# A change to a kernel

A Trainium2 kernel in raw Bass. Each change is traced through the code before it is run; then its result is given, and at the end why.

## The inputs

From the reference program:

~~~python
D_MODEL = 1024
BATCH = 1
SEQ = 256
DEPTH = 2
HEAD_DIM = 64
ROPE_DIM = HEAD_DIM // 4
NOPE_DIM = HEAD_DIM - ROPE_DIM
ROPE_THETA = 500000.0
N_HEADS_A = (3 * D_MODEL // 8) // HEAD_DIM
A_WIDTH = N_HEADS_A * HEAD_DIM
KV_LATENT = D_MODEL // 8
N_IDX_HEADS = 4
IDX_DIM = 64
IDX_ROPE_DIM = IDX_DIM // 4
TOPK_MAX = 256
N_POOL_GROUPS = 4
POOL_WINDOWS = (2, 4, 8, 16)
POOL_WIDTH = D_MODEL // 4
POOL_GROUP_DIM = POOL_WIDTH // N_POOL_GROUPS
N_HEADS_C = (D_MODEL // 4) // HEAD_DIM
C_WIDTH = N_HEADS_C * HEAD_DIM
N_BRANCHES = 3
IN_SIZES = (A_WIDTH, KV_LATENT, ROPE_DIM, N_IDX_HEADS * IDX_DIM, IDX_DIM, N_IDX_HEADS,
            POOL_WIDTH, C_WIDTH, C_WIDTH, C_WIDTH, N_BRANCHES * D_MODEL)
IN_WIDTH = sum(IN_SIZES)
Q_BLOCK = 128
N_SUPER = 4
D_FF = 2816
N_EXPERTS = 8
TOP_K = 2
D_FF_EXPERT = D_FF // TOP_K
RMS_EPS = 1e-6
N_DENSE = (DEPTH + 1) // 2
N_MOE = DEPTH // 2
kernel_name = "hybrid_dsa_pool_stickbreak_moe_block"
_drawn_inputs = setup_inputs
def setup_inputs(seed: int = 0) -> dict:
    key = jax.random.key(seed)
    ks = jax.random.split(key, 22)
    f32 = jnp.float32
    def nrm(k, shape, fan_in):
        return jax.random.normal(k, shape, f32) * fan_in ** -0.5
    return {
        "x": jax.random.normal(ks[0], (BATCH, SEQ, D_MODEL), f32),
        "c": jax.random.normal(ks[1], (BATCH, D_MODEL), f32),
        "positions": jnp.broadcast_to(jnp.arange(SEQ, dtype=jnp.int32), (BATCH, SEQ)),
        "w_ada": nrm(ks[2], (DEPTH, D_MODEL, 6 * D_MODEL), D_MODEL),
        "b_ada": 0.02 * jax.random.normal(ks[3], (DEPTH, 6 * D_MODEL), f32),
        "norm_gains": 1.0 + 0.05 * jax.random.normal(ks[4], (DEPTH, 4, D_MODEL), f32),
        "w_in": nrm(ks[5], (DEPTH, D_MODEL, IN_WIDTH), D_MODEL),
        "g_kv_latent": 1.0 + 0.05 * jax.random.normal(ks[6], (DEPTH, KV_LATENT), f32),
        "w_uk": nrm(ks[7], (DEPTH, KV_LATENT, NOPE_DIM), KV_LATENT),
        "w_uv": nrm(ks[8], (DEPTH, KV_LATENT, HEAD_DIM), KV_LATENT),
        "w_pool": nrm(ks[9], (DEPTH, N_POOL_GROUPS, POOL_GROUP_DIM, POOL_GROUP_DIM), POOL_GROUP_DIM),
        "pool_scale": 1.0 + 0.1 * jax.random.normal(ks[10], (DEPTH, POOL_WIDTH), f32),
        "w_br_a": nrm(ks[11], (DEPTH, A_WIDTH, D_MODEL), A_WIDTH),
        "w_br_b": nrm(ks[12], (DEPTH, POOL_WIDTH, D_MODEL), POOL_WIDTH),
        "w_br_c": nrm(ks[13], (DEPTH, C_WIDTH, D_MODEL), C_WIDTH),
        "w_out": nrm(ks[14], (DEPTH, D_MODEL, D_MODEL), D_MODEL),
        "w_gate_dense": nrm(ks[15], (N_DENSE, D_MODEL, D_FF), D_MODEL),
        "w_up_dense": nrm(ks[16], (N_DENSE, D_MODEL, D_FF), D_MODEL),
        "w_down_dense": nrm(ks[17], (N_DENSE, D_FF, D_MODEL), D_FF),
        "w_router": nrm(ks[18], (N_MOE, D_MODEL, N_EXPERTS), D_MODEL),
        "w_gate_moe": nrm(ks[19], (N_MOE, N_EXPERTS, D_MODEL, D_FF_EXPERT), D_MODEL),
        "w_up_moe": nrm(ks[20], (N_MOE, N_EXPERTS, D_MODEL, D_FF_EXPERT), D_MODEL),
        "w_down_moe": nrm(ks[21], (N_MOE, N_EXPERTS, D_FF_EXPERT, D_MODEL), D_FF_EXPERT),
    }
def setup_inputs(seed=0):
    import zlib
    import numpy as np
    out = dict(_drawn_inputs(seed))
    spreads = {}
    factors = {}
    for name, (base, spread) in spreads.items():
        noise = np.random.default_rng([zlib.crc32(name.encode()), seed]).standard_normal(out[name].shape)
        drawn = base * np.exp(spread * noise) if base else spread * noise
        out[name] = jnp.asarray(drawn.astype(out[name].dtype))
    for name, factor in factors.items():
        out[name] = (out[name] * factor).astype(out[name].dtype)
    return out
~~~

## The kernel

This version passes the check below. Parts that the changes do not touch are left out, as marked.

~~~python
from contextlib import ExitStack
import numpy as np
import concourse.bass as bass
from concourse import mybir
P = 128
F32 = mybir.dt.float32
I32 = mybir.dt.int32
ALU = mybir.AluOpType
ACT = mybir.ActivationFunctionType
AX = mybir.AxisListType
HEAD = 64
ROPE = HEAD // 4
# ... lines 13 to 24 left out
def shape_constants():
    r = np.arange(P)
    row, col = r[:, None], r[None, :]
    parts = {
        "ident": (row == col).astype(np.float32),
        "ones": np.ones((P, P), np.float32),
        "neg_from": -(row >= col).astype(np.float32),
        "neg_ones": -np.ones((P, P), np.float32),
# ... lines 33 to 38 stand in the diff
    for st in range(2):
        s = r[:, None] + P * st
        for g, w in enumerate(WINDOWS):
            inside = (s <= t) & (s > t - w)
            band = np.where(inside, np.float32(1) / np.minimum(t + 1, w).astype(np.float32), np.float32(0))
            parts[f"band{st}{g}"] = (band - (s == t)).astype(np.float32)
    e = np.arange(8)
    parts["earlier8"] = np.broadcast_to((e[None, :] < e[:, None]).astype(np.float32).reshape(1, 64), (P, 64))
# ... lines 47 to 50 left out
    return np.ascontiguousarray(np.concatenate(list(parts.values()), axis=1)), offsets
def build_trunk(nc, x_in, c, positions, w_ada, b_ada, norm_gains, w_in, g_kv_latent, w_uk, w_uv,
                w_pool, pool_scale, w_br_a, w_br_b, w_br_c, w_out, w_gate_dense, w_up_dense,
                w_down_dense, w_router, w_gate_moe, w_up_moe, w_down_moe, consts, const_at, out):
    DEPTH, D, IN_WIDTH = w_in.shape
    T = x_in.shape[1]
    TT = T // P
    KD = D // P
# ... lines 59 to 61 left out
    E, _, FE = w_gate_moe.shape[1:]
    FF = w_gate_dense.shape[2]
# ... lines 64 to 75 left out
    NATW = C_QC
    NS, SLOTW = 9, KD * 256
# ... lines 78 to 81 left out
    F_CHUNKS = [(256 * j, min(256, FE - 256 * j)) for j in range((FE + 255) // 256)]
    FT = FE // P
    UNIT = 3 * len(F_CHUNKS)
    assert UNIT % NS == 0
    DENSE_UNITS = FF // FE
# ... lines 87 to 97 left out
    NCH = len(F_CHUNKS)
# ... lines 99 to 114 left out
    TURNS = UNIT // NS
    KINDS = ("gate", "up", "down")
# ... lines 117 to 121 left out
    def job(bank, *key):
        JOBS.append((key, bank))
    for l in range(DEPTH):
# ... lines 125 to 129 left out
        for j in range(NIN):
# ... lines 131 to 150 left out
            if 11 <= j < 11 + HC:
                job(4 + (j - 11) % 2, "stick", l, j - 11)
        if l == 0:
            for a in ada_beside(NIN - 1):
                job(2 + a % 2, "ada", 0, a)
        for t in range(TT):
            for b in ([4, 5] if t == 0 else [4, 5, 6, 7]):
                job(b, "logit", l, t, b)
            for kt in range(t + 1):
                for b in (0, 1):
                    job(b, "pT", l, t, kt, b)
            job(2, "av", l, t)
        for m in range(4):
            for b in (4, 5, 6):
                job(b, "br", l, m, b)
        for b in range(4):
            job(b, "y", l, b)
        for j in range(4):
# ... lines 169 to 174 stand in the diff
                job(f % 3, "gu", u, f)
                if f == 0 and u > 0:
                    pass
                for a in ADA_AFTER.get(g - 1, ()):
                    job(3, "ada", 1, a)
                if f == FT - 1:
                    for b in range(4):
                        job(4 + b, "down", u, b)
            for a in ADA_AFTER.get(DENSE_UNITS * FT - 1, ()):
                job(3, "ada", 1, a)
# ... lines 185 to 189 left out
    MOE_FIRST = list(seen)
    GU_PER = [len([f for f in range(FT) if f % 3 == b]) for b in range(3)]
    assert HC == 4 and NIN >= 18 and (NADA - 8) % 2 == 0
    ctx = ExitStack()
    with ctx:
        def sb(name, shape, dt=F32):
            return ctx.enter_context(nc.sbuf_tensor(name, shape, dt))
        def sem(name):
            return ctx.enter_context(nc.semaphore(name))
        ps = ctx.enter_context(nc.psum_tensor("ps", [P, 8, 512], F32))
# ... lines 200 to 202 left out
        xn = sb("xn", [P, TT, D])
# ... lines 204 to 207 left out
        hid = big[:, TT * D:TT * D + 2 * T].rearrange("p (b t) -> p b t", b=2)
        sig = big[:, TT * D + 2 * T:TT * D + 4 * T].rearrange("p (b t) -> p b t", b=2)
        gsig = big[:, TT * D + 4 * T:TT * D + 6 * T].rearrange("p (b t) -> p b t", b=2)
# ... lines 211 to 213 left out
        natP = sb("natP", [P, TT, NATW])
        vc = sb("vc", [P, TT, WC])
        qkc = sb("qkc", [P, 4, T])
        trs = sb("trs", [P, 8, P])
        qT = sb("qT", [P, 3, T])
# ... lines 219 to 244 left out
        gcol = sb("gcol", [P, DEPTH, 2, KD])
        modc = sb("modc", [P, DEPTH, 4, KD])
# ... lines 247 to 250 left out
        wroute = sb("wroute", [P, KD, E])
        comb = sb("comb", [P, TT, E])
        ss = sb("ss", [P, DEPTH * 5, TT])
        var = sb("var", [P, DEPTH * 5, TT])
        guess = sb("guess", [P, DEPTH * 5, TT])
        newt = sb("newt", [P, 2, TT])
        rstd = sb("rstd", [P, DEPTH * 5, TT])
        nmax = sb("nmax", [P, DEPTH, TT, HA])
        psum_exp = sb("psum_exp", [P, DEPTH, TT, HA])
        pinv = sb("pinv", [P, DEPTH, TT, HA])
# ... lines 261 to 266 stand in the diff
        ident, ones = const("ident"), const("ones")
        loaded = [sem(f"slot_loaded{i}") for i in range(NS)]
        full = [sem(f"bank_full{i}") for i in range(8)]
        free = [sem(f"bank_emptied{i}") for i in range(8)]
        x_loaded = sem("x_loaded")
# ... lines 272 to 297 left out
        out_used = sem("out_rows_used")
        x_added = sem("x_added")
        acc0 = sem("expert_sum_cleared")
        sig_done = sem("sigmoid_done")
        gate_prod = sem("gate_product")
# ... lines 303 to 308 stand in the diff
        block = ctx.enter_context(nc.Block())
        def slot(key):
            return load_number(key) % NS
        def wait_loaded(eng, key, turn=0):
            n = load_number(key)
            eng.wait_ge(loaded[n % NS], turn * 16 + 16 * (n // NS + 1))
        def wait_full(eng, *key):
            eng.wait_ge(full[BANK[key]], ORD[key] + 1)
        def wait_free(eng, *key):
            if ORD[key]:
                eng.wait_ge(free[BANK[key]], ORD[key])
        def wait_read(eng, *key):
            eng.wait_ge(free[BANK[key]], ORD[key] + 1)
        def bank(*key):
            return ps[:, BANK[key], :]
        def full_of(*key):
            return full[BANK[key]]
        def free_of(*key):
            return free[BANK[key]]
# ... lines 328 to 337 left out
        def wait_released(eng, key):
            kind, l, j = key
            if kind == "ada":
                eng.wait_ge(acc_done, ada_index(l, j) + 1)
            elif kind == "in":
                wait_full(eng, "in", l, j)
            elif kind == "br":
                wait_full(eng, "br", l, 3, (4, 4, 5, 6)[j])
            elif kind == "out":
                if j < 3:
                    eng.wait_ge(out_used, 3 * l + j + 1)
                else:
                    wait_full(eng, "y", l, 3)
            elif kind == "down":
                if j < NCH - 1:
                    eng.wait_ge(down_used, l * (FT - 1) + 2 * j + 2)
                else:
                    wait_full(eng, "down", l, 3)
# ... lines 356 to 366 stand in the diff
            nk = P * (t + 1)
# ... lines 368 to 373 stand in the diff
                small.append((gcol[:, l, n, :], norm_gains[l, 2 * n].rearrange("(k p) -> p k", p=P)))
            small.append((glat[:, l:l + 1], g_kv_latent[l].rearrange("(p a) -> p a", a=1)))
            small.append((pscale[:, l, :], pool_scale[l].rearrange("(k p) -> p k", p=P)))
            small.append((wukv[:, l, 0:NOPE], w_uk[l]))
            small.append((wukv[:, l, NOPE:NOPE + HEAD], w_uv[l]))
# ... lines 379 to 384 left out
        def _(sp):
            def place(s, w, n=KD):
                return ring[:, s, 0:n * w].rearrange("p (k n) -> p k n", k=n)
            def columns(s, matrix, c0, w):
                return sp.dma_start(place(s, w), matrix[:, c0:c0 + w].rearrange("(k p) n -> p k n", p=P))
            def rows(s, matrix, r0, n):
                return sp.dma_start(place(s, D, n), matrix[r0:r0 + n * P, :].rearrange("(k p) n -> p k n", p=P))
            for n, key in enumerate(LOADS):
# ... lines 393 to 395 left out
                kind, l, j = key
# ... lines 397 to 412 left out
            def expert_load(i, e):
                ch, kind = i // 3, KINDS[i % 3]
# ... lines 415 to 434 left out
            for i in range(NS, UNIT):
                wait_released_moe(sp, KINDS[(i - NS) % 3], (i - NS) // 3, E - 1)
# ... lines 437 to 442 left out
        def _(pool):
# ... lines 444 to 450 left out
            def gain_row(l, seg):
                b = GTG[(l, seg)]
                row = norm_gains[l, 1 if seg == 2 else 3]
                pool.dma_start(gtg[:, b, :], row.rearrange("(a n) -> a n", a=1).to_broadcast([P, D])).then_inc(gain_loaded[b], 16)
# ... lines 455 to 475 left out
        def _(pe):
            def mm(o, a, b, start, stop, **kw):
                return pe.matmul(o, a, b, start=start, stop=stop, **kw)
            def w_tile(key, w, n=KD):
                return ring[:, slot(key), 0:n * w].rearrange("p (k n) -> p k n", k=n)
            def half_rows(h):
                return slice(HEAD * (h % 2), HEAD * (h % 2) + HEAD)
            def ada_product(l, a):
# ... lines 484 to 492 left out
                last.then_inc(full_of("ada", l, a), 1)
            def transpose_x(name, l):
                for j in range(4):
# ... lines 496 to 499 left out
                    last.then_inc(full_of(name, l, j), 1)
                for j in range(4):
                    wait_read(pe, name, l, j)
            def transposes(l):
# ... lines 504 to 508 left out
                for n, group in enumerate(groups):
# ... lines 510 to 513 left out
                    last.then_inc(full_of("tr", l, n), 1)
            def indexer(l):
# ... lines 516 to 518 left out
                for t in range(TT):
                    nk = P * (t + 1)
                    for par in range(2):
# ... lines 522 to 525 left out
                        last.then_inc(full_of("idx", l, t, par), 1)
            def latent_and_pool(l):
# ... lines 528 to 530 left out
                last.then_inc(full_of("ukv", l), 1)
# ... lines 532 to 537 left out
                last.then_inc(full_of("pool", l), 1)
# ... lines 539 to 542 left out
                last.then_inc(full_of("kT", l), 1)
# ... lines 544 to 547 left out
                last.then_inc(full_of("yb", l), 1)
            def stick_logits(l, h):
# ... lines 550 to 558 left out
                mm(b[:, T:T + P], ident, const("before"), False, True, skip_group_check=True).then_inc(full_of("stick", l, h), 1)
            def stick_sums(l, h):
# ... lines 561 to 565 left out
                mm(b[:, T:T + P], const("neg_from"), s[:, T:T + P], False, True, skip_group_check=True).then_inc(full_of("stick2", l, h), 1)
            def stick_values(l, h):
# ... lines 568 to 574 left out
                last.then_inc(stick_av if h % 2 == 0 else full_of(*key), 1)
            def softmax_head_products(l, t):
# ... lines 577 to 581 left out
                for i, h in enumerate(LOGIT_ORDER):
# ... lines 583 to 587 left out
                    if ends:
                        last.then_inc(full[b], 1)
                for kt in range(t + 1):
                    for b in (0, 1):
# ... lines 592 to 597 left out
                        last.then_inc(full[b], 1)
# ... lines 599 to 605 left out
                last.then_inc(full_of("av", l, t), 1)
            def unit(name, e, turn):
                moe = name == "moe"
                def down(f):
                    ch, r = f // 2, f % 2
                    if r == 0:
                        wait_loaded(pe, ("down", name, ch), turn)
                    if moe:
                        pe.wait_ge(free[f % 3], e * GU_PER[f % 3] + MOE_FIRST[f % 3] + f // 3 + 1)
                    else:
                        wait_read(pe, "gu", name, f)
                    if f == 0:
                        for b in range(4):
                            if moe:
                                pe.wait_ge(free[4 + b], e + MOE_FIRST[4 + b])
                            else:
                                wait_free(pe, "down", name, b)
                    w = w_tile(("down", name, ch), D, F_CHUNKS[ch][1] // P)
                    for b in range(4):
                        t, half = b // 2, b % 2
                        last = mm(ps[:, 4 + b, :], hid[:, f % 2, t * P:(t + 1) * P],
# ... lines 627 to 633 stand in the diff
                    if r == 0:
                        wait_loaded(pe, ("gate", name, ch), turn)
                        wait_loaded(pe, ("up", name, ch), turn)
                    if moe:
                        pe.wait_ge(free[b], e * GU_PER[b] + MOE_FIRST[b] + f // 3)
                    else:
                        wait_free(pe, "gu", name, f)
                    for half, kind in enumerate(("gate", "up")):
                        w = w_tile((kind, name, ch), F_CHUNKS[ch][1])
                        for k in range(KD):
                            last = mm(ps[:, b, half * T:(half + 1) * T], w[:, k, r * P:(r + 1) * P], hT[:, k, :], k == 0, k == KD - 1)
                    last.then_inc(full[b], 1)
                    if f > 0:
                        down(f - 1)
                    if not moe:
# ... lines 649 to 654 stand in the diff
                    for a in range(8):
                        ada_product(0, a)
                pe.wait_ge(xn_done, 4 * l + 2)
                transpose_x("xT", l)
                for j, (c0, w) in enumerate(W_IN_SLOTS):
                    wait_loaded(pe, ("in", l, j))
                    wait_free(pe, "in", l, j)
                    wt, b = w_tile(("in", l, j), w), bank("in", l, j)
                    for m in range(2):
                        for k in range(KD):
                            if j <= 4 or j == 7:
                                last = mm(b[:, m * 256:m * 256 + w], hT[:, k, m * P:(m + 1) * P], wt[:, k, :], k == 0, k == KD - 1)
                            else:
                                last = mm(b[:, m * T:(m + 1) * T], wt[:, k, m * P:(m + 1) * P], hT[:, k, :], k == 0, k == KD - 1)
                    last.then_inc(full_of("in", l, j), 1)
# ... lines 670 to 698 left out
                for m in range(4):
                    for b, parts in branch.items():
# ... lines 701 to 706 left out
                        last.then_inc(full[b], 1)
                for b in range(4):
                    wait_free(pe, "y", l, b)
                for j in range(4):
                    wait_loaded(pe, ("out", l, j))
                    pe.wait_ge(merged, 4 * l + j + 1)
                    for b in range(4):
                        t, half = b // 2, b % 2
                        for k in range(2):
                            last = mm(ps[:, b, :], hT[:, 2 * j + k, t * P:(t + 1) * P],
                                      w_tile(("out", l, j), D, 2)[:, k, half * 512:(half + 1) * 512],
                                      j == 0 and k == 0, j == 3 and k == 1)
                        if j == 3:
                            last.then_inc(full[b], 1)
# ... lines 721 to 724 left out
                if l == 0:
                    for u in range(DENSE_UNITS):
                        unit(u, u, 0)
                    for a in ADA_AFTER.get(DENSE_UNITS * FT - 1, ()):
                        ada_product(1, a)
                else:
                    wait_free(pe, "route", l)
                    for t in range(TT):
# ... lines 733 to 740 stand in the diff
            def link(ins):
                chain[0] += 1
                ins.then_inc(a_chain, 1)
                act.wait_ge(a_chain, chain[0])
            def squares(n, t, src, junk):
                act.activation(junk, src, ACT.Square, accum_out=ss[:, n, t:t + 1]).then_inc(ss_done, 1)
            def guess_rstd(n):
                act.wait_ge(var_done, n + 1)
                link(act.activation(guess[:, n, :], var[:, n, :], ACT.Ln))
                act.activation(guess[:, n, :], guess[:, n, :], ACT.Exp, scale=-0.5).then_inc(guess_done, 1)
            def modulate(name, l, which):
                for j in (1, 3):
                    wait_full(act, name, l, j)
                    for m in range(2):
                        k = 2 * j + m
                        last = act.activation(hT[:, k, :], bank(name, l, j)[:, m * T:(m + 1) * T], ACT.Identity,
                                              scale=modc[:, l, 2 * which + 1, k:k + 1], bias=modc[:, l, 2 * which, k:k + 1])
                    last.then_inc(free_of(name, l, j), 1)
            def copy_out(key, dst, src, scale=1.0):
                wait_full(act, *key)
                act.activation(dst, src, ACT.Copy, scale=scale).then_inc(free_of(*key), 1)
# ... lines 762 to 764 left out
            act.activation(cond[:, :], c_col[:, :], ACT.Sigmoid).then_inc(cond_sig, 1)
            act.wait_ge(angles, 1)
            act.activation(cs[:, :, :, :], red[:, :, :, :], ACT.Sin).then_inc(tables, 1)
            for l in range(DEPTH):
# ... lines 769 to 778 left out
                for j in range(20):
                    key = ("in", l, j)
                    b = bank(*key)
                    if j < 5:
                        c0, w = W_IN_SLOTS[j]
                        copy_out(key, natP[:, :, c0:c0 + w], pairs(b, w))
                        if j == 1:
                            act.wait_ge(free_of(*key), ORD[key] + 1)
# ... lines 787 to 797 left out
                    if j == 7:
# ... lines 799 to 801 left out
                        act.activation(trs[:, 6:8, :], pairs(bank("tr", l, 1)[:, T:], P, 2, P), ACT.Copy,
                                       scale=glat[:, l:l + 1]).then_inc(free_of("tr", l, 1), 1)
                        copy_out(("tr", l, 2), qT[:, 0:2, :], pairs(bank("tr", l, 2)))
                        copy_out(("tr", l, 3), qT[:, 2, :], bank("tr", l, 3)[:, 0:T])
                    if j == 9:
                        for t in range(TT):
                            nk = P * (t + 1)
                            for par in range(2):
                                wait_full(act, "idx", l, t, par)
                                act.activation(relu_at(t, par), bank("idx", l, t, par)[:, 0:2 * nk], ACT.Relu)\
                                   .then_inc(free_of("idx", l, t, par), 1)
                    if j == 10:
# ... lines 814 to 818 left out
                        act.activation(va[:, :, :], u[:, :, NOPE:NOPE + HEAD], ACT.Copy).then_inc(free_of("ukv", l), 1)
# ... lines 820 to 824 left out
                        last.then_inc(free_of("yb", l), 1)
                    if 12 <= j < 12 + HC:
                        h = j - 12
                        wait_full(act, "stick2", l, h)
                        act.activation(aT[:, h % 2, :], bank("stick2", l, h)[:, 0:384], ACT.Exp).then_inc(free_of("stick2", l, h), 1)
                    if 11 <= j < 11 + HC:
# ... lines 831 to 833 left out
                        act.activation(s, bank("stick", l, h)[:, 0:384], ACT.Abs).then_inc(stick_abs, 1)
                        act.wait_ge(stick_abs, HC * l + h + 1)
                        link(act.activation(s, s, ACT.Exp, scale=-1.0))
                        act.activation(s, s, ACT.Ln, bias=1.0).then_inc(stick_log, 1)
                wait_read(act, "in", l, NIN - 1)
                act.activation(big[:, :], big[:, :], ACT.Sigmoid).then_inc(gates_done, 1)
# ... lines 840 to 849 left out
                for t in range(TT):
                    wait_full(act, "y", l, 2 * t)
                    wait_full(act, "y", l, 2 * t + 1)
                    squares(5 * l + 2, t, ps[:, 2 * t:2 * t + 2, :].rearrange("p a b -> p (a b)"), xn[:, t, :])
                guess_rstd(5 * l + 2)
                for t in range(TT):
                    act.wait_ge(x_added, TT * 2 * l + t + 1)
                    squares(5 * l + 3, t, x[:, t, :], xn[:, t, :])
# ... lines 858 to 861 left out
                if l == 0:
                    for u in range(DENSE_UNITS):
                        for f in range(FT):
                            wait_full(act, "gu", u, f)
                            act.activation(sig[:, f % 2, :], bank("gu", u, f)[:, 0:T], ACT.Sigmoid).then_inc(sig_done, 1)
# ... lines 867 to 877 stand in the diff
                        wait_read(act, "down", DENSE_UNITS - 1, 2 * t + 1)
                    else:
                        act.wait_ge(free[4 + 2 * t], MOE_FIRST[4 + 2 * t] + E)
                        act.wait_ge(free[5 + 2 * t], MOE_FIRST[5 + 2 * t] + E)
                    squares(5 * l + 4, t, yacc[:, t, :], xn[:, t, :])
                guess_rstd(5 * l + 4)
        @block.vector
        def _(dve):
            chain = [0]
            def link(ins):
                chain[0] += 1
                ins.then_inc(v_chain, 1)
                dve.wait_ge(v_chain, chain[0])
            def finish_rstd(n, width):
                dve.wait_ge(ss_done, TT * (n + 1))
                dve.tensor_scalar(var[:, n, :], ss[:, n, :], 1.0 / width, EPS, ALU.mult, ALU.add).then_inc(var_done, 1)
# ... lines 894 to 899 left out
            def normalize_x(n):
                finish_rstd(n, D)
                for t in range(TT):
                    dve.tensor_scalar(xn[:, t, :], x[:, t, :], rstd[:, n, t:t + 1], None, ALU.mult).then_inc(xn_done, 1)
            def modulate(name, l, which):
                for j in (0, 2):
# ... lines 906 to 910 left out
                    last.then_inc(free_of(name, l, j), 1)
# ... lines 912 to 923 left out
            def ada_read(l, a):
# ... lines 925 to 932 left out
                else:
                    which = 0 if seg < 2 else 1
                    scale = seg in (1, 4)
# ... lines 936 to 941 left out
                i.then_inc(free_of("ada", l, a), 1)
# ... lines 943 to 975 left out
            def stick(l, h):
                dve.wait_ge(stick_abs, HC * l + h + 1)
                r, s = rel[:, h % 2, :], spl[:, h % 2, :]
                dve.tensor_scalar(r, bank("stick", l, h)[:, 0:384], 0.0, None, ALU.max).then_inc(free_of("stick", l, h), 1)
                dve.wait_ge(free_of("stick", l, h), ORD[("stick", l, h)] + 1)
                dve.wait_ge(stick_log, HC * l + h + 1)
                dve.tensor_tensor(s, r, s, ALU.add).then_inc(stick_sp, 1)
            def softmax(l, t):
                nk = P * (t + 1)
                for b in ([4, 5] if t == 0 else [4, 5, 6, 7]):
# ... lines 986 to 990 left out
                    dve.scalar_tensor_tensor(out=o, in0=i, scalar=HEAD ** -0.5, in1=take[:, t:t + 1, 0:nk].to_broadcast([P, n, nk]),
                                             op0=ALU.mult, op1=ALU.add).then_inc(free[b], 1)
                    dve.wait_ge(free[b], ORD[("logit", l, t, b)] + 1)
# ... lines 994 to 1001 left out
                for kt in range(t + 1):
                    wait_full(dve, "pT", l, t, kt, 0)
                    dve.tensor_copy(pT[:, kt, 0:3 * P], bank("pT", l, t, kt, 0)[:, 0:3 * P]).then_inc(free_of("pT", l, t, kt, 0), 1)
            def merge(l):
                dve.wait_ge(gates_done, l + 1)
                for m in range(4):
                    if m > 0:
                        dve.wait_ge(merged, 4 * l + m)
                    for i, b in enumerate((4, 5, 6)):
                        wait_full(dve, "br", l, m, b)
                        g = gT[:, 8 * i + 2 * m:8 * i + 2 * m + 2, :].rearrange("p a t -> p (a t)")
                        dve.tensor_tensor(multi[:, i, :], ps[:, b, :], g, ALU.mult).then_inc(free[b], 1)
# ... lines 1014 to 1017 left out
            def add_residual(n, t, halves, g):
# ... lines 1019 to 1027 left out
                dve.tensor_tensor(x[:, t, :], x[:, t, :], resid, ALU.add).then_inc(x_added, 1)
                dve.wait_ge(x_added, TT * ((n // 5) * 2 + (1 if n % 5 == 4 else 0)) + t + 1)
            def route():
                wait_full(dve, "route", 1)
                lgt = rsm[:, 0, :]
                link_free = dve.tensor_copy(lgt, bank("route", 1)[:, 0:TT * E])
                link_free.then_inc(free_of("route", 1), 1)
                wait_read(dve, "route", 1)
                l3 = lgt.rearrange("p (t e) -> p t e", t=TT)
                v4 = [rout[:, i, :].rearrange("p (t e o) -> p t e o", t=TT, e=E) for i in range(2)]
                other = l3.unsqueeze(2).to_broadcast([P, TT, E, E])
                own = l3.unsqueeze(3).to_broadcast([P, TT, E, E])
                early = const("earlier8").rearrange("p (a e o) -> p a e o", a=1, e=E).to_broadcast([P, TT, E, E])
                dve.tensor_tensor(v4[0], other, own, ALU.is_gt)
                link(dve.tensor_tensor(v4[1], other, own, ALU.is_equal))
                link(dve.tensor_tensor(v4[1], v4[1], early, ALU.mult))
                link(dve.tensor_tensor(v4[0], v4[0], v4[1], ALU.add))
                rank = rsm[:, 1, :]
                link(dve.tensor_reduce(rank, v4[0].rearrange("p t e o -> p (t e) o"), AX.X, ALU.add))
                pick = [rsm[:, 2 + i, :] for i in range(2)]
                for i in range(2):
                    link(dve.tensor_scalar(pick[i], rank, float(i), None, ALU.is_equal))
# ... lines 1050 to 1055 stand in the diff
                dve.wait_ge(route_e, 1)
                e2, p1, p2 = rsm[:, 5, 0:TT], rsm[:, 5, TT:2 * TT], rsm[:, 5, 2 * TT:3 * TT]
                link(dve.tensor_scalar(p2, e2, 1.0, None, ALU.add))
                link(dve.reciprocal(p1, p2))
                link(dve.tensor_tensor(p2, e2, p1, ALU.mult))
                for i, p in enumerate((p1, p2)):
                    link(dve.tensor_tensor(both[i].rearrange("p (t e) -> p t e", t=TT), pick[i].rearrange("p (t e) -> p t e", t=TT),
# ... lines 1063 to 1068 stand in the diff
                dve.wait_ge(gate_prod, count + 1)
                dve.tensor_tensor(hid[:, f % 2, :], ps[:, b, T:2 * T], gsig[:, f % 2, :], ALU.mult).then_inc(free[b], 1)
            def add_unit(b, e):
                t, half = b // 2, b % 2
                o = yacc[:, t, half * 512:(half + 1) * 512]
                dve.scalar_tensor_tensor(out=o, in0=ps[:, 4 + b, :], scalar=comb[:, t, bass.ds(e, 1)] if not isinstance(e, int) else comb[:, t, e:e + 1],
                                         in1=o, op0=ALU.mult, op1=ALU.add).then_inc(free[4 + b], 1)
            dve.wait_ge(cond_sig, 1)
            link(dve.tensor_tensor(cond[:, :], cond[:, :], c_col[:, :], ALU.mult))
# ... lines 1078 to 1098 left out
            for l in range(DEPTH):
# ... lines 1100 to 1117 left out
                dve.tensor_copy(kn[:, :, HEAD:HEAD + ROPE], natP[:, :, C_KR:C_KR + ROPE]).then_inc(q_ready, 1)
# ... lines 1119 to 1121 left out
                dve.tensor_copy(ki[:, :, HEAD:P], natP[:, :, C_KI:C_KI + HEAD]).then_inc(qi_ready, 1)
                for t in range(TT):
                    choose(l, t)
                for j in range(11, NIN):
# ... lines 1126 to 1128 left out
                    if 13 <= j < 13 + HC and j % 2 == 0:
                        g = (j - 14) // 2
                        wait_full(dve, "yc", l, g)
                        dve.tensor_copy(ycT[:, g, :], bank("yc", l, g)[:, 0:T]).then_inc(free_of("yc", l, g), 1)
# ... lines 1133 to 1139 left out
                for t in range(TT):
                    add_residual(5 * l + 2, t, [(ps[:, 2 * t + h, :], (free[2 * t + h], ORD[("y", l, 2 * t + h)] + 1)) for h in range(2)], GTG[(l, 2)])
# ... lines 1142 to 1144 left out
                if l == 0:
                    for u in range(DENSE_UNITS):
                        for f in range(FT):
                            g = u * FT + f
                            hidden(f % 3, f, g)
                            for a in ADA_AFTER.get(g - 1, ()):
                                ada_read(1, a)
                            for a in ADA_AFTER.get(g, ()):
                                ada_sum(1, a)
                        for b in range(4):
                            wait_full(dve, "down", u, b)
                            add_unit(b, u)
# ... lines 1157 to 1166 stand in the diff
                finish_rstd(5 * l + 4, D)
                for t in range(TT):
                    add_residual(5 * l + 4, t, [(yacc[:, t, 512 * h:512 * h + 512], None) for h in range(2)], GTG[(l, 5)])
_NAMES = ["x", "c", "positions", "w_ada", "b_ada", "norm_gains", "w_in", "g_kv_latent", "w_uk", "w_uv", "w_pool",
          "pool_scale", "w_br_a", "w_br_b", "w_br_c", "w_out", "w_gate_dense", "w_up_dense", "w_down_dense",
          "w_router", "w_gate_moe", "w_up_moe", "w_down_moe"]
def kernel(**inputs):
# ... lines 1174 to 1178 left out
    for name in _NAMES + ["consts"]:
        a = consts if name == "consts" else np.ascontiguousarray(inputs[name])
        arrays["in_" + name] = a
        aps.append(nc.dram_tensor("in_" + name, a.shape, mybir.dt.from_np(a.dtype), kind="ExternalInput").ap())
    y = nc.dram_tensor("y", inputs["x"].shape, F32, kind="ExternalOutput").ap()
# ... lines 1184 to 1186 left out
~~~

## The check

Each version is built for the chip and then run in the instruction-level simulator with its race detector on. The run must end, and the outputs must be finite and agree with the reference within bounds. A version can fail by a data race, a semaphore race, a deadlock, NaN or inf, wrong values, a read of memory that it has not written, or a refusal by the build. The simulator fills memory that was never written with NaN and refuses most reads of bytes that still belong to an earlier tile. The race detector takes semaphore waits and drains, with what follows from them, as order. Queue order serves between TensorE's matmuls and transposes, except in the row-tile case below; on another engine it does not order a compute instruction's write after an earlier compute instruction's read, whatever the distance. It also counts as data races, when nothing orders them, two engines on one PSUM bank and 32-partition quadrant, reads included; two matmuls from different row tiles of one tiling mode into one bank and quadrant; and two Pool instructions in which different Q7 cores both read or both write the same 16 partitions, the cores being counted from each operand's start partition. A wait on an engine's compute instruction covers its earlier compute instructions. Most reads of SBUF or PSUM bytes last written under another tensor's name are refused, padding included.

## Change 1, to the kernel above

~~~diff
--- before.py
+++ after.py
@@ -33,6 +33,8 @@
         "before": np.where(row < col, 0.0, FAR).astype(np.float32),
         "causal": (col <= row).astype(np.float32),
         "not_causal": np.where(col <= row, 0.0, NOT_CAUSAL).astype(np.float32),
+        "earlier": (row < col).astype(np.float32),
+        "place": np.broadcast_to(np.arange(P, dtype=np.float32)[None, :], (P, P)),
         "inv_freq": np.broadcast_to((np.float32(THETA) ** (-np.arange(0, ROPE, 2, dtype=np.float32) / np.float32(ROPE)))[None, :], (P, HALF)).astype(np.float32),
     }
     t = np.arange(2 * P)[None, :]
@@ -169,6 +171,7 @@
             job(4 + j, "hT", l, j)
         if l == 1:
             job(2, "route", l)
+            job(2, "count", l)
         if l == 0:
             for g in range(DENSE_UNITS * FT):
                 u, f = g // FT, g % FT
@@ -261,6 +264,14 @@
         top8 = sb("top8", [P, 8])
         rout = multi[:, :, :].rearrange("p a b -> p (a b)")[:, 768:768 + 3 * TT * E * E].rearrange("p (a n) -> p a n", a=3)
         rsm = sb("rsm", [P, 6, TT * E])
+        picked = sb("picked", [P, TT, E])
+        place_of = sb("place_of", [P, TT, E + 1])
+        tokens_of = sb("tokens_of", [P, E], I32)
+        xg = natP[:, :, :].rearrange("p t n -> p (t n)")[:, 0:KD * P].rearrange("p (k s) -> p k s", k=KD)
+        yg = natP[:, :, :].rearrange("p t n -> p (t n)")[:, KD * P:KD * P + D]
+        sel = qT[:, 0, :].rearrange("p (t s) -> p t s", t=TT)
+        selT = qT[:, 1, :]
+        hidT = trs[:, 0:4, :].rearrange("p (b r) s -> p b r s", b=2)
         def const(name):
             at, n = const_at[name]
             return cst[:, at:at + n]
@@ -303,6 +314,20 @@
         down_used = sem("down_rows_used")
         route_d = sem("route_difference")
         route_e = sem("route_exp")
+        picked_done = sem("picked")
+        sel_ready = sem("selection_ready")
+        sel_turned = sem("selection_turned")
+        selT_ready = sem("turned_selection_ready")
+        gathered = sem("tokens_gathered")
+        xg_ready = sem("gathered_tokens_ready")
+        gu_used = sem("gate_and_up_weights_used")
+        few_sig = sem("few_sigmoid")
+        few_prod = sem("few_gate_product")
+        few_hid = sem("few_hidden")
+        few_turned = sem("few_hidden_turned")
+        few_hidT = sem("few_turned_hidden_ready")
+        few_sum = sem("few_down_products")
+        few_yg = sem("few_result_ready")
         v_chain = sem("vector_chain")
         a_chain = sem("scalar_chain")
         stored = sem("stored")
@@ -356,11 +381,10 @@
             else:
                 wait_full(eng, "gu", l, min(2 * j + 1, FT - 1))
         def wait_released_moe(eng, kind, ch, e):
-            f = min(2 * ch + 1, FT - 1)
             if kind != "down":
-                eng.wait_ge(full[f % 3], e * GU_PER[f % 3] + MOE_FIRST[f % 3] + f // 3 + 1)
+                eng.wait_ge(gu_used, e * NCH + ch + 1)
             elif ch < NCH - 1:
-                eng.wait_ge(down_used, e * (FT - 1) + DENSE_UNITS * (FT - 1) + 2 * ch + 2)
+                eng.wait_ge(down_used, e * (NCH - 1) + DENSE_UNITS * (FT - 1) + ch + 1)
             else:
                 eng.wait_ge(full[7], e + MOE_FIRST[7] + 1)
         def relu_at(t, par):
@@ -368,6 +392,17 @@
             m = multi[:, :, :].rearrange("p a b -> p (a b)")
             at = par * 2 * nk if t == 0 else 512 + par * 2 * nk
             return m[:, at:at + 2 * nk]
+        FEW = {"tensor": [(few_turned, NCH), (few_sum, 2)],
+               "scalar": [(few_sig, NCH), (few_hidT, NCH)],
+               "vector": [(few_prod, NCH), (few_hid, NCH), (few_yg, 2)]}
+        MANY = {"tensor": [(full[b], GU_PER[b]) for b in range(3)],
+                "scalar": [(sig_done, FT)],
+                "vector": [(free[b], GU_PER[b]) for b in range(3)] + [(gate_prod, FT)]}
+        def stand_in(eng, signals):
+            for s, n in signals:
+                eng.sem_inc(s, n)
+        def has_many(eng, e):
+            return eng.value_load(tokens_of[0:1, bass.ds(e, 1)], min_val=0, max_val=T) > P
         small = [(cst[:, :], consts), (pos_i[:, :], positions[0].rearrange("(t p) -> p t", p=P))]
         for l in range(DEPTH):
             for n in range(2):
@@ -627,7 +662,9 @@
                                   w[:, r, half * 512:(half + 1) * 512], f == 0, f == FT - 1)
                         if f == FT - 1:
                             last.then_inc(full[4 + b], 1)
-                    if f < FT - 1:
+                        elif moe and b == 0 and (r == 0 or f == FT - 2):
+                            last.then_inc(gu_used, 1)
+                    if f < FT - 1 and (r == 1 or not moe):
                         last.then_inc(down_used, 1)
                 for f in range(FT):
                     ch, r, b = f // 2, f % 2, f % 3
@@ -649,6 +686,58 @@
                         for a in ADA_AFTER.get(name * FT + f - 1, ()):
                             ada_product(1, a)
                 down(FT - 1)
+            def gather(e):
+                pe.wait_ge(sel_ready, e + 1)
+                for k in range(KD):
+                    for t in range(TT):
+                        last = mm(ps[:, k // 4, (k % 4) * P:(k % 4 + 1) * P], xn[:, t, k * P:(k + 1) * P], sel[:, t, :], t == 0, t == 1)
+                last.then_inc(gathered, 1)
+            def few_tokens(e, turn):
+                def gate_up(ch):
+                    w = F_CHUNKS[ch][1]
+                    for half, kind in enumerate(("gate", "up")):
+                        wait_loaded(pe, (kind, "moe", ch), turn)
+                        wt = w_tile((kind, "moe", ch), w)
+                        for k in range(KD):
+                            last = mm(ps[:, ch % 2, half * 256:half * 256 + w], xg[:, k, :], wt[:, k, :], k == 0, k == KD - 1)
+                    last.then_inc(gu_used, 1)
+                def turn_hidden(ch):
+                    pe.wait_ge(few_hid, e * NCH + ch + 1)
+                    for r in range(F_CHUNKS[ch][1] // P):
+                        last = pe.transpose(ps[:, 2, (2 * (ch % 2) + r) * P:(2 * (ch % 2) + r + 1) * P], hid[:, ch % 2, r * P:(r + 1) * P], ident)
+                    last.then_inc(few_turned, 1)
+                def down(ch):
+                    n = F_CHUNKS[ch][1] // P
+                    wait_loaded(pe, ("down", "moe", ch), turn)
+                    w = w_tile(("down", "moe", ch), D, n)
+                    pe.wait_ge(few_hidT, e * NCH + ch + 1)
+                    if ch == 0:
+                        pe.wait_ge(free[7], e + MOE_FIRST[7])
+                    for half, b in enumerate((3, 7)):
+                        for r in range(n):
+                            last = mm(ps[:, b, :], hidT[:, ch % 2, r, :], w[:, r, half * 512:(half + 1) * 512],
+                                      ch == 0 and r == 0, ch == NCH - 1 and r == n - 1)
+                        if ch == NCH - 1:
+                            last.then_inc(few_sum, 1)
+                    if ch < NCH - 1:
+                        last.then_inc(down_used, 1)
+                for ch in range(NCH):
+                    gate_up(ch)
+                    if ch > 1:
+                        down(ch - 2)
+                    if ch > 0:
+                        turn_hidden(ch - 1)
+                down(NCH - 2)
+                turn_hidden(NCH - 1)
+                gather(e + 1)
+                down(NCH - 1)
+                for half in range(2):
+                    pe.wait_ge(few_yg, 2 * e + half + 1)
+                    for t in range(TT):
+                        b = 4 + 2 * t + half
+                        pe.wait_ge(free[b], e + MOE_FIRST[b])
+                        mm(ps[:, b, :], selT[:, t * P:(t + 1) * P], yg[:, half * 512:(half + 1) * 512], True, True).then_inc(full[b], 1)
+                stand_in(pe, MANY["tensor"])
             pe.wait_ge(small_loaded, SMALL)
             for l in range(DEPTH):
                 if l == 0:
@@ -733,8 +822,29 @@
                         for k in range(KD):
                             last = mm(bank("route", l)[:, t * E:(t + 1) * E], hT[:, k, t * P:(t + 1) * P], wroute[:, k, :], k == 0, k == KD - 1)
                     last.then_inc(full_of("route", l), 1)
+                    pe.wait_ge(picked_done, 1)
+                    o = bank("count", l)
+                    for t in range(TT):
+                        if t == 1:
+                            mm(o[:, E:2 * E], ones, picked[:, 0, :], True, False)
+                        mm(o[:, t * E:(t + 1) * E], const("earlier"), picked[:, t, :], t == 0, True)
+                    for t in range(TT):
+                        last = mm(o[:, 2 * E:3 * E], ones, picked[:, t, :], t == 0, t == 1)
+                    last.then_inc(full_of("count", l), 1)
+                    gather(0)
+                    wait_read(pe, "count", 1)
                     with pe.Fori(0, E) as e:
-                        unit("moe", e, e * TURNS)
+                        pe.wait_ge(xg_ready, e + 1)
+                        for t in range(TT):
+                            last = pe.transpose(ps[:, 3, t * P:(t + 1) * P], sel[:, t, :], ident)
+                        last.then_inc(sel_turned, 1)
+                        pe.wait_ge(selT_ready, e + 1)
+                        with pe.If(has_many(pe, e)):
+                            unit("moe", e, e * TURNS)
+                            gather(e + 1)
+                            stand_in(pe, FEW["tensor"])
+                        with pe.Else():
+                            few_tokens(e, e * TURNS)
         @block.scalar
         def _(act):
             chain = [0]
@@ -867,11 +977,38 @@
                 else:
                     act.wait_ge(route_d, 1)
                     act.activation(rsm[:, 5, 0:TT], rsm[:, 4, 0:TT], ACT.Exp).then_inc(route_e, 1)
+                    def modulate_gathered(e):
+                        act.wait_ge(gathered, e + 1)
+                        for k in range(KD):
+                            last = act.activation(xg[:, k, :], ps[:, k // 4, (k % 4) * P:(k % 4 + 1) * P], ACT.Identity,
+                                                  scale=modc[:, l, 3, k:k + 1], bias=modc[:, l, 2, k:k + 1])
+                        last.then_inc(xg_ready, 1)
+                    def turned_hidden(e, ch):
+                        act.wait_ge(few_turned, e * NCH + ch + 1)
+                        w = F_CHUNKS[ch][1]
+                        act.activation(hidT[:, ch % 2, 0:w // P, :].rearrange("p r s -> p (r s)"),
+                                       ps[:, 2, 2 * (ch % 2) * P:2 * (ch % 2) * P + w], ACT.Copy).then_inc(few_hidT, 1)
+                    modulate_gathered(0)
+                    wait_read(act, "count", 1)
                     with act.Fori(0, E) as e:
-                        for f in range(FT):
-                            b = f % 3
-                            act.wait_ge(full[b], e * GU_PER[b] + MOE_FIRST[b] + f // 3 + 1)
-                            act.activation(sig[:, f % 2, :], ps[:, b, 0:T], ACT.Sigmoid).then_inc(sig_done, 1)
+                        act.wait_ge(sel_turned, e + 1)
+                        act.activation(selT, ps[:, 3, 0:T], ACT.Copy).then_inc(selT_ready, 1)
+                        with act.If(has_many(act, e)):
+                            for f in range(FT):
+                                b = f % 3
+                                act.wait_ge(full[b], e * GU_PER[b] + MOE_FIRST[b] + f // 3 + 1)
+                                act.activation(sig[:, f % 2, :], ps[:, b, 0:T], ACT.Sigmoid).then_inc(sig_done, 1)
+                            stand_in(act, FEW["scalar"])
+                        with act.Else():
+                            for ch in range(NCH):
+                                act.wait_ge(gu_used, e * NCH + ch + 1)
+                                w = F_CHUNKS[ch][1]
+                                act.activation(sig[:, ch % 2, 0:w], ps[:, ch % 2, 0:w], ACT.Sigmoid).then_inc(few_sig, 1)
+                                if ch > 0:
+                                    turned_hidden(e, ch - 1)
+                            turned_hidden(e, NCH - 1)
+                            stand_in(act, MANY["scalar"])
+                        modulate_gathered(e + 1)
                 for t in range(TT):
                     if l == 0:
                         wait_read(act, "down", DENSE_UNITS - 1, 2 * t)
@@ -1050,6 +1187,8 @@
                 both = [rout[:, 2, TT * E * i:TT * E * (i + 1)] for i in range(2)]
                 vals = rout[:, 2, 4 * TT * E:4 * TT * E + 2 * TT].rearrange("p (i t) -> p i t", i=2)
                 for i in range(2):
+                    if i == 0:
+                        dve.tensor_tensor(picked[:, :, :].rearrange("p t e -> p (t e)"), pick[0], pick[1], ALU.add).then_inc(picked_done, 1)
                     link(dve.tensor_tensor(both[i], pick[i], lgt, ALU.mult))
                     link(dve.tensor_reduce(vals[:, i, :], both[i].rearrange("p (t e) -> p t e", t=TT), AX.X, ALU.add))
                 dve.tensor_tensor(rsm[:, 4, 0:TT], vals[:, 1, :], vals[:, 0, :], ALU.subtract).then_inc(route_d, 1)
@@ -1063,6 +1202,23 @@
                                            p.unsqueeze(2).to_broadcast([P, TT, E]), ALU.mult))
                 link(dve.tensor_tensor(comb[:, :, :], both[0].rearrange("p (t e) -> p t e", t=TT),
                                        both[1].rearrange("p (t e) -> p t e", t=TT), ALU.add))
+                wait_full(dve, "count", 1)
+                before = bank("count", 1)[:, 0:TT * E].rearrange("p (t e) -> p t e", t=TT)
+                own = place_of[:, :, 0:E]
+                link(dve.scalar_tensor_tensor(out=own, in0=before, scalar=1.0, in1=picked[:, :, :], op0=ALU.add, op1=ALU.mult))
+                link(dve.tensor_scalar(own, own, -1.0, None, ALU.add))
+                dve.tensor_copy(tokens_of[:, :], bank("count", 1)[:, 2 * E:3 * E]).then_inc(free_of("count", 1), 1)
+            def select(e):
+                for t in range(TT):
+                    last = dve.tensor_scalar(sel[:, t, :], const("place"), place_of[:, t, bass.ds(e, 1)] if not isinstance(e, int) else place_of[:, t, e:e + 1],
+                                             None, ALU.is_equal)
+                last.then_inc(sel_ready, 1)
+            def few_hidden(e, ch):
+                w = F_CHUNKS[ch][1]
+                dve.wait_ge(few_sig, e * NCH + ch + 1)
+                dve.tensor_tensor(gsig[:, ch % 2, 0:w], ps[:, ch % 2, 0:w], sig[:, ch % 2, 0:w], ALU.mult).then_inc(few_prod, 1)
+                dve.wait_ge(few_prod, e * NCH + ch + 1)
+                dve.tensor_tensor(hid[:, ch % 2, 0:w], ps[:, ch % 2, 256:256 + w], gsig[:, ch % 2, 0:w], ALU.mult).then_inc(few_hid, 1)
             def hidden(b, f, count):
                 dve.wait_ge(sig_done, count + 1)
                 dve.tensor_tensor(gsig[:, f % 2, :], ps[:, b, 0:T], sig[:, f % 2, :], ALU.mult).then_inc(gate_prod, 1)
@@ -1157,10 +1313,24 @@
                     for a in ADA_AFTER.get(DENSE_UNITS * FT - 1, ()):
                         ada_read(1, a)
                 else:
+                    link(dve.memset(place_of[:, :, E:E + 1], -1.0))
                     route()
+                    wait_read(dve, "count", 1)
+                    select(0)
                     with dve.Fori(0, E) as e:
-                        for f in range(FT):
-                            hidden(f % 3, f, e * FT + (DENSE_UNITS * FT + f))
+                        dve.wait_ge(sel_turned, e + 1)
+                        select(e + 1)
+                        with dve.If(has_many(dve, e)):
+                            for f in range(FT):
+                                hidden(f % 3, f, e * FT + (DENSE_UNITS * FT + f))
+                            stand_in(dve, FEW["vector"])
+                        with dve.Else():
+                            for ch in range(NCH):
+                                few_hidden(e, ch)
+                            for half, b in enumerate((3, 7)):
+                                dve.wait_ge(few_sum, 2 * e + half + 1)
+                                dve.tensor_copy(yg[:, half * 512:(half + 1) * 512], ps[:, b, :]).then_inc(few_yg, 1)
+                            stand_in(dve, MANY["vector"])
                         for b in range(4):
                             dve.wait_ge(full[4 + b], e + MOE_FIRST[4 + b] + 1)
                             add_unit(b, e)
~~~

### Trace

1. Hunks in order.
- Constants `earlier` (row < col) and `place` (0..127 on every row).
- Job `count` on bank 2 after `route`.
- New tensors `picked`, `place_of`, `tokens_of`. Aliases: `xg`, `yg` in natP; `sel`, `selT` in qT; `hidT` in trs.
- Fourteen semaphores.
- `wait_released_moe` moves to `gu_used` and fewer `down_used`.
- Tables `FEW`, `MANY`; `stand_in`, `has_many`.
- `unit` down increments change.
- PE gains `gather`, `few_tokens`, count matmuls, sel transposes and a branch.
- ACT gains `modulate_gathered`, `turned_hidden` and a branch.
- DVE gains `picked`, places, counts, `select`, `few_hidden` and a branch.

2. Sizes. FE = 1408, so FT = 11, NCH = 6 (last chunk 128 wide), UNIT = 18, TURNS = 2, GU_PER = [4, 4, 3]. New space is 1024 + 64 + 72 + 32 bytes per partition, a small growth whose total cannot be formed. `xg` plus `yg` needs 2048 floats of natP's 2*NATW. C_QC is in an omitted line; the sections before QC in IN_SIZES add to 1108, so 2216 floats fit if the packing follows that order. `hidT` is 4 x 128 of trs.

3. Does the count matmul accumulate properly in bank 2? t=0 writes columns 0:8 with start and stop. Columns 8:16 open with `ones, picked[:, 0, :], True, False` and close with `earlier`. Columns 16:24 take both tiles. Each group finishes before the next start; the Trainium skill's PSUM page says a start clears bits over the bank but keeps data, so finished sums survive. Writing over `route` follows `picked_done`, which follows DVE's `wait_read(dve, "route", 1)`.

4. Place values. `(before + 1) * picked - 1` is -1 for tokens not picked, otherwise the rank. Both writes are linked, and column E is memset to -1 under a link. DVE's read of `picked` follows full count, which follows `picked_done`. `tokens_of` carries free of `count`; PE, ACT and DVE each call `wait_read` on it before any `value_load`. `place_of[..., ds(e+1)]` reaches index 8 of 9, giving an all-zero sel.

5. sel. `select(0)` gives `sel_ready` 1; trip e waits `sel_turned` e+1 and gives e+2. gather(e) precedes those transposes on PE, so both readers are finished before the overwrite. Last trip: gather(8) waits 9, and 1 + 8 = 9.

6. gather writes banks 0 and 1, four 128-column parts each. First call: `y` readers were DVE residuals before select, and ACT squares that feed them through `ss_done`. xn stays normalized until ACT's final squares, after ACT has waited `gathered` 9. Later calls: few runs gather after `turn_hidden(5)`, which waits DVE's last `few_hid`; many runs it after downs that waited free for every f. `xg_ready` then guards the next PE writes.

7. Few path, gate/up banks. gate_up(ch) writes bank ch%2. gate_up(2) comes after turn_hidden(0) at ch=1, which waits `few_hid` for 0, so ACT and DVE have left bank 0. The same chain protects `sig`, `gsig` and `hid`: DVE's write of gsig for ch waits `few_sig`, then `gu_used`, reached on PE only after `few_hid` of ch-2. This also closes the write-after-read within DVE.

8. Can PE and ACT meet on bank 2? turn_hidden(ch-1) writes it while ACT may read the turn of ch-2. At ch=2 down(0) first waits `few_hidT` 6e+1, the completion of ACT's read. At the end down(4) waits 6e+5 before turn_hidden(5). Next trip, down(5) has already waited 6e+6. hidT slot reuse: turn_hidden(2) at ch=3 follows down(0) at ch=2, so the overwrite is ordered.

9. Banks 3 and 7. Sel transposes in bank 3 are read by ACT; PE waits `selT_ready` e+1 before down(0). Bank 7 waits free[7] at e+FIRST. `few_sum` 2e+1 covers bank 3 while PE fills bank 7; 2e+2 covers bank 7. PE waits `few_yg` 2e+2 before banks 5 and 7, and `few_yg` 2e+1 before 4 and 6. Writes to `selT` and `yg` follow waits on later PE work than their last readers.

10. Weight release. Many: `gu_used` on down f = 0, 2, 4, 6, 8, 9 is six; f=0 follows the matmuls of f=1, and f=9 those of f=10, so each marks its chunk. `down_used` on f = 1, 3, 5, 7, 9 is five. Few: six in gate_up, five in down. Both match `e * NCH` and `e * (NCH - 1)` beyond dense's 10 per unit. full[7] comes once, after the last chunk.

11. Could the ring stall in few? Loads 9, 10 replace gate0, up0, released at ch=0. Load 11 replaces down 0, released at ch=2, before gate_up(4) needs 12 and 13. Load 14 needs down(1), run at ch=3, before gate_up(5). No cycle appears. The expert-load loop is partly left out.

12. Do stand-ins fire too early, being sequencer work? FEW adds 6, 2; 6, 6; 6, 6, 2. MANY adds 4, 4, 3; 11; 4, 4, 3 and 11. These equal one trip of the other branch. Early firing of free[0..2] would matter only if a bank read hid behind it: banks 0 and 1 are guarded by `few_hid` and `xg_ready`, bank 2 by `few_hidT`. Earlier real increments were waited through the gather and turn chains, so counts do not mix.

13. Values. xg is [d, slot] with modc 3 and 2, as modulate with which=1. Gate/up is [slot, ff], hidT [ff, slot], yg [slot, d], selT [slot, token]; bank 4+2t+half matches `add_unit`. Empty slots hold finite bias results that selT multiplies by zero. Chunk 5 uses 128 columns and one r throughout. At most 128 tokens enter this branch, and every selected slot exists.

14. Operands: PSUM is touched only by PE, ACT and DVE; DVE instructions take one PSUM tensor input; PSUM writes are fp32. `yacc` accumulation between experts is ordered by PE's free[b] wait before the next full[b].

15. Forecast: no fault follows from the printed lines. The riskiest access is turn_hidden's write to bank 2 beside ACT's read, closed by `pe.wait_ge(few_hidT, e * NCH + ch + 1)` in the preceding down. Residual doubt lies in NATW, total space and the omitted load loop. A pass is expected.

Verdict before the run: it passes the check (chance of passing: 82 in 100).

### Result

The version passed the check.

## Why change 1 passed

A near version failed with a data race:

~~~text
PsumBankConflict: PSUM bank conflict (core 0): Activation READ(ps) and the earlier PE WRITE(ps) both use PSUM bank 0, partitions 0-31, and nothing orders them: the earlier instruction is PE instruction #1695 and engine Activation is only synchronized with PE instructions through #1687.
Prior Instruction I-3278 :  PE Matmult out=[dt.float32@ps_set+256:[[4096, 128], [1, 256]]] in=[dt.float32@ring_set+14080:[[18432, 128], [1, 256]], dt.float32@natP_set+896:[[2216, 128], [1, 128]]] start_tensor_calc=False stop_tensor_calc=True tile_size=(128, 128) tile_position=(0, 0)  update:S[gate_and_up_weights_used]++1
[cut]
~~~

From that version to this one (the hunks that bear on the fault; 5 others are left out):

~~~diff
--- before.py
+++ after.py
@@ -323,5 +322,4 @@
         xg_ready = sem("gathered_tokens_ready")
         gu_used = sem("gate_and_up_weights_used")
-        few_gate = sem("few_gate_products")
         few_sig = sem("few_sigmoid")
         few_prod = sem("few_gate_product")
@@ -395,5 +393,5 @@
             at = par * 2 * nk if t == 0 else 512 + par * 2 * nk
             return m[:, at:at + 2 * nk]
-        FEW = {"tensor": [(few_gate, NCH), (few_turned, NCH), (few_sum, 2)],
+        FEW = {"tensor": [(few_turned, NCH), (few_sum, 2)],
                "scalar": [(few_sig, NCH), (few_hidT, NCH)],
                "vector": [(few_prod, NCH), (few_hid, NCH), (few_yg, 2)]}
@@ -703,5 +701,5 @@
                         for k in range(KD):
                             last = mm(ps[:, ch % 2, half * 256:half * 256 + w], xg[:, k, :], wt[:, k, :], k == 0, k == KD - 1)
-                        last.then_inc(few_gate if half == 0 else gu_used, 1)
+                    last.then_inc(gu_used, 1)
                 def turn_hidden(ch):
                     pe.wait_ge(few_hid, e * NCH + ch + 1)
@@ -1004,5 +1002,5 @@
                         with act.Else():
                             for ch in range(NCH):
-                                act.wait_ge(few_gate, e * NCH + ch + 1)
+                                act.wait_ge(gu_used, e * NCH + ch + 1)
                                 w = F_CHUNKS[ch][1]
                                 act.activation(sig[:, ch % 2, 0:w], ps[:, ch % 2, 0:w], ACT.Sigmoid).then_inc(few_sig, 1)
@@ -1221,5 +1219,4 @@
                 dve.tensor_tensor(gsig[:, ch % 2, 0:w], ps[:, ch % 2, 0:w], sig[:, ch % 2, 0:w], ALU.mult).then_inc(few_prod, 1)
                 dve.wait_ge(few_prod, e * NCH + ch + 1)
-                dve.wait_ge(gu_used, e * NCH + ch + 1)
                 dve.tensor_tensor(hid[:, ch % 2, 0:w], ps[:, ch % 2, 256:256 + w], gsig[:, ch % 2, 0:w], ALU.mult).then_inc(few_hid, 1)
             def hidden(b, f, count):
~~~

The easiest place to break is bank `ch % 2` in the few-token branch. Gate products fill columns 0:256 and up products columns 256:512 of one PSUM bank. ScalarE reads the gate half for `ACT.Sigmoid`. Here `last.then_inc(gu_used, 1)` stands after both halves, and ScalarE runs `act.wait_ge(gu_used, e * NCH + ch + 1)`, so its read and VectorE's later reads follow every write.

The near version incremented `few_gate` after the gate half, and ScalarE waited only on that. Its message names a ScalarE read of bank 0 and PE instruction #1695, writing `ps_set+256` with `gate_and_up_weights_used`: the last up product. ScalarE was synchronized through #1687, eight instructions earlier; with KD = 8, that fits the last gate product. The columns are disjoint, yet the bank and quadrant are the same.

The deciding rule is in the message and in the Trainium skill's PSUM page: two engines may not use one bank and 32-partition quadrant at once, disjoint columns included. VectorE's direct `gu_used` wait could go, because `few_sig` now follows `gu_used`. Reuse is closed by `pe.wait_ge(few_hid, e * NCH + ch + 1)` in `turn_hidden`, which PE runs for chunk `ch - 2` before `gate_up(ch)` writes that bank again.

On a chip. No chip run of this version is shown, and a pass in the simulator leaves that open.

The trace in hindsight. Step 7 decided it, partly: it closes bank reuse by `few_hid` and names `gu_used` in the chain. It never asks whether ScalarE's gate read can meet the up products of the same chunk, the hazard the near run shows. The width in step 2 rested on an omitted line; the natP stride of 2216 in the near message confirms that "2216 floats fit", above the 2048 needed. Step 11 rested partly on the omitted expert-load loop; the pass settles for the simulator that it ends and that space suffices. Whether the check's inputs take both branches is not shown.

To carry over. When two products share one PSUM bank and 32-partition quadrant and another engine reads the first, check that its wait covers the last write to that bank, or that the later write waits for the read, since disjoint columns do not separate engines.
